# A change to a kernel

A Trainium2 kernel in Tile. Each change is traced through the code before it is run; then its result is given, and at the end why.

## The inputs

From the reference program:

~~~python
D_MODEL = 1024
BATCH = 1
SEQ = 256
DEPTH = 2
CHUNK = 128
N_SGU_GROUPS = 8
SGU_WIDTH = D_MODEL
SGU_GROUP = SGU_WIDTH // N_SGU_GROUPS
DIFF_HEAD_DIM = 64
N_DIFF_HEADS = D_MODEL // (2 * DIFF_HEAD_DIM)
DIFF_QK_WIDTH = N_DIFF_HEADS * 2 * DIFF_HEAD_DIM
DIFF_V_WIDTH = N_DIFF_HEADS * 2 * DIFF_HEAD_DIM
Q_BLOCK = 128
ROPE_THETA = 10000.0
N_BRANCH = 2
IN_WIDTH = 2 * SGU_WIDTH + 2 * DIFF_QK_WIDTH + DIFF_V_WIDTH + N_BRANCH * D_MODEL
SPLITS = [SGU_WIDTH, 2 * SGU_WIDTH, 2 * SGU_WIDTH + DIFF_QK_WIDTH,
          2 * SGU_WIDTH + 2 * DIFF_QK_WIDTH,
          2 * SGU_WIDTH + 2 * DIFF_QK_WIDTH + DIFF_V_WIDTH]
D_FF = 2816
ALPHA = (2.0 * DEPTH) ** 0.25
BETA = (8.0 * DEPTH) ** -0.25
LN_EPS = 1e-5
DEPTH_2 = 1
GRID_W = 64
CTX_LEN = 256
NA_HEADS = 8
NA_HEAD_DIM = 64
NA_WIN_ROWS = 8
NA_WIN_COLS = 16
GLA_HEADS = 4
GLA_DK = 64
GLA_DV = 128
GLA_GATE_RANK = 16
GLA_GATE_TAU = 16.0
GLA_LOG_ALPHA_MIN = -1.0
GLA_CHUNK = 64
N_MOD = 6
NORM_EPS = 1e-6
def setup_inputs(seed=0):
    out = dict(first_inputs(seed))
    for name, value in second_inputs(seed + 1).items():
        if name != "x":
            out[name + "_2"] = value
    return out
def setup_inputs(seed=0):
    import zlib
    import numpy as np
    out = dict(_drawn_inputs(seed))
    spreads = {}
    factors = {'gate_b': 8.0,
     'sgu_ln_g': 8.0,
     'sgu_ln_b': 8.0,
     'sgu_b': 8.0,
     'lam': 3.629,
     'diff_ln_g': 8.0,
     'b_mod_2': 2.829,
     'norm1_g_2': 5.413,
     'norm2_g_2': 3.695,
     'na_q_norm_g_2': 8.0,
     'na_k_norm_g_2': 8.0,
     'na_rpb_2': 8.0,
     'gla_norm_g_2': 8.0}
    for name, (base, spread) in spreads.items():
        noise = np.random.default_rng([zlib.crc32(name.encode()), seed]).standard_normal(out[name].shape)
        drawn = base * np.exp(spread * noise) if base else spread * noise
        out[name] = __import__('jax').numpy.asarray(drawn.astype(out[name].dtype))
    for name, factor in factors.items():
        out[name] = (out[name] * factor).astype(out[name].dtype)
    return out
~~~

## The kernel

This version passes the check below. Parts that the changes do not touch are left out, as marked.

~~~python
import math
from contextlib import ExitStack
import numpy as np
import concourse.bass as bass
import concourse.tile as tile
from concourse import mybir
from concourse._compat import with_exitstack
F32 = mybir.dt.float32
F32R = mybir.dt.float32r
BF16 = mybir.dt.bfloat16
I32 = mybir.dt.int32
AF = mybir.ActivationFunctionType
ALU = mybir.AluOpType
AX = mybir.AxisListType
PSUM = bass.MemoryType.PSUM
D = 1024
DEPTH = 2
D_FF = 2816
ALPHA = (2.0 * DEPTH) ** 0.25
LN_EPS = 1e-5
B2 = 2.5
MV = 0.3
MA = 0.1
MP = 0.2
HB = 5
BL = 0.6
NSLOT = 8
NRAW = 4
P = 128
def lam_init(layer):
    return 0.8 - 0.6 * math.exp(-0.3 * layer)
def block512(src, idx, c0, pieces=None, nk=8):
    pieces = pieces or [(src, c0, 512)]
    return [[(idx, 2 * i + j, pieces) for j in range(2)] for i in range(nk // 2)]
def rows1024(src, idx, k):
    return [(idx, k, [(src, 0, 512)]), (idx, k, [(src, 512, 512)])]
class Group:
    tiles = (0, 1)
    def __init__(self, name, slots, entries, first, last, parts=1):
        self.name, self.slots, self.entries = name, slots, entries
        self.first, self.last, self.parts = first, last, parts
def pair(name, blocks, parts=1):
    slots, entries = [], []
    for b, bl in enumerate(blocks):
        for s in bl:
            slots.append(s)
            entries.append([(s[0][1], b), (s[1][1], b)])
    return Group(name, slots, entries, True, True, parts)
def ffn_groups(ix, w1="ffn_w1", w3="ffn_w3", w2="ffn_w2"):
    out = []
    for j in range(5):
        out.append(pair("gu", [block512(w1, ix, 512 * j), block512(w3, ix, 512 * j)], 1 if j == 0 else 2))
    out.append(pair("gu5", [block512(None, ix, 0, [(w1, 2560, 256), (w3, 2560, 256)])]))
    cuts = [0, 4, 8, 14, 22]
    for a, b in zip(cuts, cuts[1:]):
        out.append(Group("w2", [rows1024(w2, ix, k) for k in range(a, b)],
                         [[(k, 0), (k, 1)] for k in range(a, b)], a == 0, b == 22))
    return out
def wide(name, src, ix, c0, parts=2):
    return pair(name, [block512(src, ix, c0), block512(src, ix, c0 + 512)], parts)
def mixer_groups(l):
    i = (l,)
    return [
        wide("q", "w_in", i, 2048, 1), wide("k", "w_in", i, 3072), wide("val", "w_in", i, 4096),
        wide("u", "w_in", i, 0), wide("v", "w_in", i, 1024),
        wide("gate0", "w_in", i, 5120), wide("wbA", "w_branch", (l, 0), 0),
        wide("gate1", "w_in", i, 6144), wide("wbB", "w_branch", (l, 1), 0, 1),
        wide("wout", "w_out", i, 0, 1),
    ]
def second_groups():
    i = (0,)
    w = "w_in_2"
    def tall(name, src):
        return Group(name, [rows1024(src, i, k) for k in range(4)], [[(k, 0), (k, 1)] for k in range(4)], True, True)
    out = [
# ... lines 76 to 83 left out
        g.tiles = (2, 3, 0, 1)
    return out
def stages():
    out = []
    for l in range(DEPTH):
        out += [("ffn", l, 0, ffn_groups((l, 0))), ("mixer", l, 0, mixer_groups(l)),
                ("ffn", l, 1, ffn_groups((l, 1)))]
    out += [("second", 0, 0, second_groups()),
            ("ffn2", 0, 0, ffn_groups((0,), "w_ffn_gate_2", "w_ffn_up_2", "w_ffn_down_2"))]
    return out
def pack_weights(inputs, groups):
    slots = [s for g in groups for s in g.slots]
    out = np.empty((len(slots), P, 1024), np.float32)
    for n, s in enumerate(slots):
        for j, (idx, k, pieces) in enumerate(s):
            c = 512 * j
            for src, c0, w in pieces:
                out[n, :, c:c + w] = inputs[src][idx][k * P:(k + 1) * P, c0:c0 + w]
                c += w
    return out
# ... lines 104 to 117 left out
    same = j // 64 == i // 64
# ... lines 119 to 123 left out
def bias_layout(rpb):
    q, k = np.arange(256)[:, None], np.arange(256)[None, :]
    cq, ck = q % 64, k % 64
    start = np.clip(cq - 8, 0, 48)
    inside = (ck >= start) & (ck < start + 16)
    b = rpb[:, k // 64 - q // 64 + 7, np.clip(ck - cq, -15, 15) + 15]
    b = np.where(inside[None], b, np.float32(-1e30))
    return np.ascontiguousarray(b.reshape(2, 4, 2, P, 256).transpose(2, 0, 3, 1, 4))
KINDS = {AF.Silu: "silu", AF.Gelu: "gelu", AF.Exp: "exp", AF.Tanh: "exp", AF.Ln: "ln"}
class Emitter:
    def __init__(self, nc):
        self.nc = nc
        self.now = 0.0
        self.dve_t = 0.0
        self.act_t = 0.0
        self.dma_t = 0.0
        self.held = 0
        self.tasks = []
        self.table = None
        self.current = None
        self.locks = {}
        self.fill = None
    def _n(self, ap):
        n = 1
        for d in ap.shape[1:]:
            n *= d
        return n
    def V(self, fn, out, n=None):
        n = n if n is not None else self._n(out)
        self.dve_t = max(self.dve_t, self.now) + 0.08 + n / 960.0
        fn()
        return self.dve_t + MV
    def tt(self, out, a, b, op):
        return self.V(lambda: self.nc.vector.tensor_tensor(out=out, in0=a, in1=b, op=op), out)
    def stt(self, out, a, s, b, op0, op1, accum=None):
        kw = {"accum_out": accum} if accum is not None else {}
        return self.V(lambda: self.nc.vector.scalar_tensor_tensor(
            out=out, in0=a, scalar=s, in1=b, op0=op0, op1=op1, **kw), out)
    def ts(self, out, a, s1, op0, s2=None, op1=None):
        kw = {"op1": op1} if op1 is not None else {}
        return self.V(lambda: self.nc.vector.tensor_scalar(
            out=out, in0=a, scalar1=s1, scalar2=s2, op0=op0, **kw), out)
    def vcopy(self, out, a):
        return self.V(lambda: self.nc.vector.tensor_copy(out, a), out)
    def A(self, out, a, func, **kw):
        n = self._n(out)
        kind = KINDS.get(func)
        if kind and kind != self.table:
            self.act_t = max(self.act_t, self.now) + 1.3
            self.table = kind
        self.act_t = max(self.act_t, self.now) + 0.2 + n / 1200.0
        self.nc.scalar.activation(out=out, in_=a, func=func, **kw)
        return self.act_t + MA
    def acopy(self, out, a):
        n = self._n(out)
        self.act_t = max(self.act_t, self.now) + 0.2 + n / 1200.0
        self.nc.scalar.copy(out=out, in_=a)
        return self.act_t + MA
    def mm(self, out, lhsT, rhs, start, stop, passes=1):
        n = self._n(out)
        self.now += (max(n, 64) / 2400.0 + 0.0025) * passes
        self.nc.tensor.matmul(out, lhsT=lhsT, rhs=rhs, start=start, stop=stop)
        return self.now + MP
    def transpose(self, out, a, ident):
        self.now += 0.11
        self.nc.tensor.transpose(out, a, ident)
        return self.now + MP
    def spawn(self, gen):
        self.tasks.append([0.0, gen])
    def _ready(self, w):
        return w() if callable(w) else w <= self.now
    def par(self, *gens):
        left = [len(gens)]
        def run(g):
            yield from g
            left[0] -= 1
        at = next((i + 1 for i, task in enumerate(self.tasks) if task is self.current), len(self.tasks))
        self.tasks[at:at] = [[0.0, run(g)] for g in gens]
        yield lambda: left[0] == 0
# ... lines 203 to 215 left out
    def step(self):
        self.run_tasks()
        if self.fill:
            self.fill()
    def wait(self, cond, what=""):
        n = 0
        while not cond():
            self.step()
            if cond():
                return
            self.now += 0.2
            n += 1
            assert n < 5000, ("stuck", what)
    def drain(self):
        self.wait(lambda: not self.tasks, "drain")
    def lock(self, name, items):
        self.locks[name] = [(0.0, i) for i in items]
    def _free(self, name):
        return [f for f in self.locks[name] if f[0] <= self.now]
    def _take(self, name):
        f = min(self._free(name), key=lambda f: f[0])
        self.locks[name].remove(f)
        return f[1]
    def acquire(self, name):
        yield lambda: bool(self._free(name))
        return self._take(name)
    def acquire2(self, name):
        yield lambda: len(self._free(name)) >= 2
        return self._take(name), self._take(name)
    def release(self, name, item, at=0.0):
        self.locks[name].append((at, item))
@with_exitstack
def block_kernel(ctx, tc, ins, out, nstages=None):
    nc = tc.nc
    ctx.enter_context(tc.manual_schedule())
    E = Emitter(nc)
    sb = ctx.enter_context(tc.tile_pool(name="sb", bufs=1))
    pp = ctx.enter_context(tc.tile_pool(name="pp", bufs=1, space=PSUM))
    uid = [0]
    def T(shape, dt=F32, tag=None):
        uid[0] += 1
        nm = f"t{uid[0]}"
        return sb.tile(shape, dt, name=nm, tag=tag or nm)
# ... lines 259 to 265 left out
    S = {"dma": 0, "split": 0, "use": 0, "step": 0}
# ... lines 267 to 276 left out
    def load_next():
        n = S["dma"]
        nc.sync.dma_start(out=raw[n % NRAW], in_=ins["w"][n])
        E.dma_t = max(E.dma_t, E.now) + 1.46
        raw_at[n] = E.dma_t + 2.0
        S["dma"] += 1
# ... lines 283 to 286 left out
        hi, lo = slot[:2]
        r = raw[n % NRAW]
        E.act_t = max(E.act_t, raw_at[n])
        e = E.acopy(hi, r)
        E.dve_t = max(E.dve_t, e)
# ... lines 292 to 295 left out
    def consumed(n):
        slot = held.pop(n)
        if slot[2] is not None and extra[slot[2]] == "retiring":
            extra[slot[2]] = "gone"
        else:
            free.append(slot)
    def join(key, hi, lo):
        assert extra.get(key, "gone") == "gone"
        extra[key] = "in"
        free.append((hi, lo, key))
    def retire(*keys):
        for key in keys:
            if extra.get(key, "gone") == "in":
                mine = [s for s in free if s[2] == key]
                if mine:
                    free.remove(mine[0])
                extra[key] = "gone" if mine else "retiring"
    def gone(key):
        return extra.get(key, "gone") == "gone"
    def can_split():
        return S["split"] < nslots and bool(free)
    def fill():
        while can_split() and raw_at[S["split"]] < E.now + 0.5:
            ahead = (first_step[S["split"]] - S["step"]) * 1.29
            lim = B2 if ahead < HB else (BL if E.held == 0 else 0.0)
            if max(E.dve_t, E.act_t) >= E.now + lim:
                break
            split_next()
    E.fill = fill
    mm = [pp.tile([P, 2, 512], F32, name=f"mm{t}") for t in range(2)]
    mmfree = [True, True]
    E.lock("tr", [pp.tile([P, 512], F32, name=f"tr{i}") for i in range(2)])
    sm_tile = pp.tile([P, 2, 512], F32, name="sm")
    E.lock("sm", [sm_tile])
    ident = T([P, P])
    nc.scalar.dma_start(out=ident, in_=ins["ident"])
    identb = T([P, P], BF16)
    maskb = T([P, P], BF16)
    nc.gpsimd.memset(maskb, 0.0)
    nc.gpsimd.affine_select(out=maskb, in_=maskb, pattern=[[-1, P]], compare_op=ALU.is_ge, fill=-1e30,
                            base=0, channel_multiplier=1)
    def bload(dst, src1d, n=D):
        nc.gpsimd.dma_start(out=dst, in_=src1d.unsqueeze(0).to_broadcast([P, n]))
    inv = T([P, 1])
    nc.gpsimd.memset(inv, -1.0 / D)
    x = [T([P, D]) for _ in range(2)]
    xT = [(T([P, 8, P], F32R), T([P, 8, P], F32R)) for _ in range(2)]
    xready = [0, 0]
    xhalf = [set(), set()]
# ... lines 345 to 348 left out
    def tab_task(*srcs, wait=0.0):
        d = {}
        def go():
            yield E.now + wait
            for i, src in enumerate(srcs):
                d[i] = yield from E.acquire("tab")
                bload(d[i], src)
        E.spawn(go())
        return d
    def tab_done(d, *which):
        for i in which:
            E.release("tab", d[i])
    def big(i, shape, dt=F32):
        assert gone(f"big{i}")
        return T(shape, dt, tag=f"big{i}")
    def join_big(*which):
        for i in which:
            a = big(i, [P, 2, 1024], F32R)
            join(f"big{i}", a[:, 0], a[:, 1])
    def join_h2(j):
        join(f"h2_{j}", T([P, 1024], F32R, f"h2_{2 * j}"), T([P, 1024], F32R, f"h2_{2 * j + 1}"))
    def rsqrt(v, y, t, eps, scale=None):
        one_col = v.shape[-1] == 1
        def square():
            if one_col:
                E.stt(t, y, y, v, ALU.mult, ALU.mult)
            else:
                E.tt(t, y, y, ALU.mult)
                E.tt(t, t, v, ALU.mult)
        if scale is None:
            E.ts(v, v, eps, ALU.add)
        else:
            E.ts(v, v, scale, ALU.mult, eps, ALU.add)
        E.ts(t.bitcast(I32), v.bitcast(I32), 1, ALU.logical_shift_right)
        E.ts(y.bitcast(I32), t.bitcast(I32), -1, ALU.mult, -553440320, ALU.add)
        square()
        E.stt(y, t, 1.66063108, y, ALU.subtract, ALU.mult)
        square()
        E.stt(t, t, -2.25160819, t, ALU.add, ALU.mult)
        E.stt(y, t, 2.28137177, y, ALU.add, ALU.mult)
        E.dve_t += 1.0
        return E.dve_t + 0.1
    def transpose4(src, hi, lo, w=4, scale=None):
        tr = yield from E.acquire("tr")
        for i in range(w):
            e = E.transpose(tr[:, i * P:(i + 1) * P], src[:, i * P:(i + 1) * P], ident)
        yield e
        trv = tr[:, :w * P].rearrange("p (k n) -> p k n", n=P)
        if scale is None:
            E.acopy(hi, trv)
        else:
            E.A(hi, trv, AF.Identity, scale=scale)
        yield E.act_t - 0.2
        if scale is None:
            e = E.tt(lo, trv, hi.bitcast(F32), ALU.subtract)
        else:
            e = E.stt(lo, trv, scale, hi.bitcast(F32), ALU.mult, ALU.subtract)
        E.release("tr", tr, e)
        return e
    def layernorm(y, dst, g, b, s, junk):
        halves = [slice(512 * h, 512 * h + 512) for h in range(2)]
        e = E.stt(s[:, 2:3], s[:, 0:1], s[:, 1:2], inv, ALU.add, ALU.mult)
        E.dve_t += 0.1
        yield e
        E.A(junk, y, AF.Square, bias=s[:, 2:3], accum_out=s[:, 3:4])
        e = E.act_t
        for c in halves:
            E.stt(y[:, c], y[:, c], s[:, 2:3], g[:, c], ALU.add, ALU.mult)
        yield e
        rsqrt(s[:, 3:4], s[:, 4:5], s[:, 5:6], LN_EPS, 1.0 / D)
        return [E.stt(dst[:, c], y[:, c], s[:, 4:5], b[:, c], ALU.mult, ALU.add) for c in halves]
    def residual_ln(t, tg, ti, final, after=None):
# ... lines 421 to 428 left out
        mmfree[t] = True
        ends = yield from layernorm(y, x[t], g, b, s, x[t])
        def half(h, e):
            c = slice(512 * h, 512 * h + 512)
            k = slice(4 * h, 4 * h + 4)
            yield e
            if final:
                nc.scalar.dma_start(out=out[0, t * P:(t + 1) * P, c], in_=x[t][:, c])
            elif after is None:
                yield from transpose4(x[t][:, c], xT[t][0][:, k], xT[t][1][:, k])
                xdone(t, h)
        yield from E.par(*[half(h, e) for h, e in enumerate(ends)])
        E.held -= 1
        E.release("tmp", y)
        E.release("stat", s)
        if t == 1:
            tab_done(tg, ti, ti + 1)
        if after is not None:
            yield from after(t)
    def merge_half(t, h, y, e, flags):
        yield e
        k = slice(4 * h, 4 * h + 4)
        yield from transpose4(y[:, 512 * h:512 * h + 512], xT[t][0][:, k], xT[t][1][:, k], scale=0.5)
        flags["m"][t] = 8 if flags["m"][t] else 4
    def xdone(t, h):
        xhalf[t].add(h)
        xready[t] = 8 if len(xhalf[t]) == 2 else 4 if 0 in xhalf[t] else 0
    def xreset(t):
        xhalf[t].clear()
        xready[t] = 0
    def run_group(g, lhs, ready, evac, width=None, mark=None):
        tiles = g.tiles
# ... lines 461 to 507 left out
    def xT_lhs(t):
        return [lambda k: xT[t][0][:, k], lambda k: xT[t][1][:, k]]
    def x_ready(t):
        return xready[t]
    def ffn(groups, scale, tail, joins=True):
        hT = [None] * 6
        E.lock("half", [T([P, 512], tag=f"hx{i}") for i in range(4)])
# ... lines 515 to 534 left out
        def h_lhs(t):
            n = slice(t * P, t * P + P)
            return [lambda k: hT[k // 4][:, 0, k % 4, n], lambda k: hT[k // 4][:, 1, k % 4, n]]
# ... lines 538 to 544 left out
                def ev(t):
                    xreset(t)
                    return tail(t)
# ... lines 548 to 576 left out
    def mixer(l, groups, final=False, before_second=False):
        E.lock("ex", [T([P, 2, 256], tag=f"hx{i}") for i in range(3)])
        qT = big(0, [P, 2, 8, P])
        kT = big(1, [P, 8, 256])
        M = {}
        def lazy(i):
            yield lambda: gone(f"big{i}")
            if i not in M:
                M[i] = big(i, [P, 2, D])
            return M[i]
        th0 = [T([P, D], tag=f"b5{c}") for c in "ab"]
        hT2 = []
        F = {n: [0, 0] for n in ("q", "k", "val", "ha", "hb", "m", "o", "hbgo", "sgu")}
# ... lines 590 to 626 left out
        def evac_val(t):
            val = yield from lazy(2)
            for h in range(2):
                e = E.acopy(val[:, t, 512 * h:512 * h + 512], mm[t][:, h])
            mmfree[t] = True
            yield e
            F["val"][t] = 1
        heads = [(t, h) for t in range(2) for h in range(8)]
        ss = [None, None]
        def att_worker():
            while heads:
                t, h = heads.pop(0)
                yield lambda: F["q"][t] and all(F["k"][:t + 1]) and all(F["val"][:t + 1])
                if h == 0:
                    ss[t] = yield from E.acquire("stat")
                nk = P * (t + 1)
                s = yield from E.acquire("sm")
                for m in range(2):
                    r = slice(64 * m, 64 * m + 64)
                    E.mm(s[:, m, :nk], qT[r, t, h], kT[r, h, :nk], True, False, 4)
                for m in range(2):
                    e = E.mm(s[:, m, nk - P:nk], identb, maskb, False, True)
                yield e
                z = yield from E.acquire("zs")
                e = E.V(lambda: nc.vector.tensor_reduce(out=z[:, 0:2], in_=s[:, :, :nk], axis=AX.X, op=ALU.max,
                                                        negate=True), None, 2 * nk)
                yield e
                ex = yield from E.acquire("ex")
                for m in range(2):
                    e = E.A(ex[:, m, :nk], s[:, m, :nk], AF.Exp, bias=z[:, m:m + 1], accum_out=z[:, 2 + m:3 + m])
                E.release("sm", s, e)
                yield e
                E.V(lambda: nc.vector.reciprocal(out=z[:, 4:6], in_=z[:, 2:4]), None, 2)
                E.ts(ex[:, 1, :nk], ex[:, 1, :nk], z[:, 5:6], ALU.mult, neglam[:, l:l + 1], ALU.mult)
                e = E.stt(ex[:, 0, :nk], ex[:, 0, :nk], z[:, 4:5], ex[:, 1, :nk], ALU.mult, ALU.add)
                E.release("zs", z)
                yield e
# ... lines 664 to 695 left out
        def evac_u(t):
            u = yield from lazy(4)
            for h in range(2):
                e = E.A(u[:, t, 512 * h:512 * h + 512], mm[t][:, h], AF.Gelu)
            mmfree[t] = True
            yield e
# ... lines 702 to 738 left out
        def evac_gate(i, t):
            dst = th0[t] if i == 0 else M[4][:, t]
            yield lambda: 2 + i in tg
            for h in range(2):
                c = slice(512 * h, 512 * h + 512)
                e = E.tt(dst[:, c], mm[t][:, h], tg[2 + i][:, c], ALU.add)
                yield e
                E.A(dst[:, c], dst[:, c], AF.Tanh, scale=0.5)
            mmfree[t] = True
            if t == 1:
                tab_done(tg, 2 + i)
        def evac_a(t):
            F["hbgo"][t] = 1
            for h in range(2):
                c = slice(512 * h, 512 * h + 512)
                e = E.stt(th0[t][:, c], th0[t][:, c], 1.0, mm[t][:, h], ALU.add, ALU.mult)
            mmfree[t] = True
            yield e
        def evac_b(t):
            y = yield from E.acquire("tmp")
            for h in range(2):
                c = slice(512 * h, 512 * h + 512)
                E.stt(y[:, c], M[4][:, t, c], 1.0, mm[t][:, h], ALU.add, ALU.mult)
                e = E.tt(y[:, c], y[:, c], th0[t][:, c], ALU.add)
            mmfree[t] = True
            E.held += 1
            yield from E.par(*[merge_half(t, h, y, e - 0.6 + 0.6 * h, F) for h in range(2)])
            E.held -= 1
            E.release("tmp", y)
        def evac_out(t):
            xreset(t)
            yield from residual_ln(t, tg, 4, final)
        def h2_lhs(t):
            return [lambda k: hT2[t][0][:, k], lambda k: hT2[t][1][:, k]]
# ... lines 773 to 780 left out
        def last_joins():
            yield lambda: F["m"] == [8, 8]
            join_big(3, 4)
            if not before_second:
                join_h2(0)
                join_h2(1)
        E.spawn(last_joins())
        for gr in groups:
# ... lines 789 to 795 left out
            else:
                run_group(gr, xT_lhs, x_ready, ev[gr.name])
    modv = T([P, 64])
    gains = T([P, 3, 8])
    bmod = T([P, 48])
    ng = T([P, 2, 8])
    qkg = T([P, 3])
    wlr = (T([P, 8, 32], F32R), T([P, 8, 32], F32R))
    zl = T([P, P])
    lrT = T([64, P])
    one = T([P, 1])
    B = {}
    def mod_stage(i):
        first = {0: 0, 2: 16, 3: 32}[i]
        w = T([P, D], tag="b5b")
        vec = [T([P, D], tag="sguw")]
        if i == 0:
            nc.gpsimd.dma_start(out=bmod, in_=ins["bmod"])
            nc.gpsimd.dma_start(out=ng, in_=ins["ng"])
            nc.gpsimd.dma_start(out=qkg, in_=ins["qkg"])
            nc.gpsimd.memset(zl, 0.0)
            nc.gpsimd.memset(zl[:, 32:33], 1.0)
            nc.gpsimd.memset(one, 1.0)
        def go():
            yield E.now + (10.0 if i else 40.0)
            if i == 0:
                vec.append((yield from E.acquire("tab")))
            for v, a in enumerate(vec):
                bload(a, ins["cc"][v])
            yield E.now + 8.0
            for a in vec:
                E.A(a, a, AF.Silu)
            for n in range(16):
                nc.gpsimd.dma_start(out=w, in_=ins["wmodT"][first + n])
                yield E.now + 8.0
                if i == 0:
                    y = yield from E.acquire("tmp")
                    E.stt(y, w, 1.0, vec[1], ALU.mult, ALU.mult, accum=modv[:, 48 + n:49 + n])
                    E.release("tmp", y)
                E.stt(w, w, 1.0, vec[0], ALU.mult, ALU.mult, accum=modv[:, first + n:first + n + 1])
            if i == 0:
                E.release("tab", vec[1])
        E.spawn(go())
    def mod_chain(src, hi, lo, gain, shift, done, hold=0):
        E.held += hold
        xn = yield from E.acquire("tmp")
        s = yield from E.acquire("stat")
        e = E.A(xn, src, AF.Square, accum_out=s[:, 0:1])
        yield e
        rsqrt(s[:, 0:1], s[:, 1:2], s[:, 2:3], 1e-6, 1.0 / D)
        ends = [E.ts(xn[:, 512 * h:512 * h + 512], src[:, 512 * h:512 * h + 512], s[:, 1:2], ALU.mult)
                for h in range(2)]
        def half(h):
            c = slice(512 * h, 512 * h + 512)
            yield ends[h]
            tr = yield from E.acquire("tr")
            for i in range(4):
                e = E.transpose(tr[:, i * P:(i + 1) * P], xn[:, 512 * h + i * P:512 * h + (i + 1) * P], ident)
            yield e
            for i in range(4):
                k = 4 * h + i
                E.A(hi[:, k], tr[:, i * P:(i + 1) * P], AF.Identity, scale=gain[:, k:k + 1], bias=shift[:, k:k + 1])
            yield E.act_t - 0.2
            for i in range(4):
                k = 4 * h + i
                E.ts(xn[:, k * P:(k + 1) * P], tr[:, i * P:(i + 1) * P], gain[:, k:k + 1], ALU.mult,
                     shift[:, k:k + 1], ALU.add)
            e = E.tt(lo[:, 4 * h:4 * h + 4], xn[:, c].rearrange("p (k n) -> p k n", n=P),
                     hi[:, 4 * h:4 * h + 4].bitcast(F32), ALU.subtract)
            E.release("tr", tr, e)
            done(h)
        yield from E.par(half(0), half(1))
        E.held -= hold
        E.release("tmp", xn)
        E.release("stat", s)
    hcready = [0, 0]
    def second_prologue():
# ... lines 873 to 876 left out
        B["chunk"] = T([P, 2])
        nc.gpsimd.dma_start(out=B["tri"], in_=ins["tri"])
        nc.gpsimd.dma_start(out=B["rope2"], in_=ins["rope2"].rearrange("(t p) a c -> p t a c", p=P))
        nc.gpsimd.dma_start(out=B["chunk"], in_=ins["chunk"])
        def go():
            yield E.now + 10.0
            E.tt(modv[:, 0:48], modv[:, 0:48], bmod, ALU.add)
            E.tt(modv[:, 48:64], modv[:, 48:64], bmod[:, 0:16], ALU.add)
            for j, c in enumerate((8, 56, 32)):
                E.stt(gains[:, j], modv[:, c:c + 8], 1.0, ng[:, j // 2], ALU.add, ALU.mult)
            E.ts(qkg[:, 0:1], qkg[:, 0:1], 0.125, ALU.mult)
            E.ts(qkg[:, 2:3], qkg[:, 2:3], 0.5, ALU.mult)
            y = yield from E.acquire("tmp")
            for j in range(2):
                nc.gpsimd.dma_start(out=y, in_=ins["ctx"][0, j * P:(j + 1) * P])
                yield E.now + 6.0
                def done(h, j=j):
                    hcready[j] += 4
                yield from mod_chain(y, hc[j][0], hc[j][1], gains[:, 1], modv[:, 48:56], done)
            nc.gpsimd.dma_start(out=y[:, 0:256], in_=ins["wlr"].rearrange("p k c -> p (k c)"))
            yield E.now + 6.0
            yv = y[:, 0:256].rearrange("p (k c) -> p k c", c=32)
            e = E.acopy(wlr[0], yv)
            yield e
            e = E.tt(wlr[1], yv, wlr[0].bitcast(F32), ALU.subtract)
            E.release("tmp", y)
            yield e
            B["wlr"] = 1
        E.spawn(go())
        def after(t):
            def done(h):
                xdone(t, h)
            yield from mod_chain(x[t], xT[t][0], xT[t][1], gains[:, 0], modv[:, 0:8], done)
        return after
    def second(groups, final):
        hc, tri, rope2, chunk = B["hc"], B["tri"], B["rope2"], B["chunk"]
        smt = sm_tile
        E.release("tr", smt[:, 0])
        E.release("tr", smt[:, 1])
        E.lock("half", [T([P, 512], tag=f"hx{i}") for i in range(4)])
        kT = big(0, [P, 4, 512])
        vna = big(1, [P, 4, 512])
        qo = big(2, [P, 2048])
        qT = qo[:, 0:1024].rearrange("p (g n) -> p g n", n=256)
        ona = qo[:, 1024:2048].rearrange("p (t n) -> p t n", n=512)
        wab = ona[0:33, 0]
# ... lines 923 to 930 left out
        N = {n: [0] * 4 for n in ("la", "z", "g", "k", "q", "o", "ogla", "ona", "m")}
        G = {"ctx": 0, "hc": 0, "lr": 0, "u": 0, "scan": 0, "att": 0, "bm": {}}
        nc.gpsimd.dma_start(out=wab, in_=ins["wab"])
        def h_lhs(i):
            tl = xT[i] if i < 2 else hc[i - 2]
            return [lambda k: tl[0][:, k], lambda k: tl[1][:, k]]
        def h_ready(i):
            return xready[i] if i < 2 else hcready[i - 2]
# ... lines 939 to 964 left out
        def lr_task(i):
            yield lambda: h_ready(i) == 8 and "wlr" in B
            b = yield from E.acquire("tr")
            tl = xT[i] if i < 2 else hc[i - 2]
            for k in range(8):
                for j, (xi, wi) in enumerate(((0, 0), (0, 1), (1, 0))):
                    e = E.mm(b[:, 0:32], tl[xi][:, k], wlr[wi][:, k], k == 0 and j == 0, k == 7 and j == 2)
            yield e
            yield from E.acquire("zl")
            e = E.acopy(zl[:, 0:32], b[:, 0:32])
            yield e
            e = E.transpose(b[:, P:2 * P], zl, ident)
            yield e
            e = E.acopy(lrT[0:33], b[0:33, P:2 * P])
            yield e
            e = E.mm(b, lrT[0:33], wab, True, True, 4)
            E.release("zl", 0)
            yield e
            e = E.acopy(la[:, i], b)
            E.release("tr", b, e)
            yield e
            N["z"][i] = 1
            G["lr"] += 1
        def gate_task(i):
            yield lambda: N["z"][i] and N["z"][i + 1]
            y = yield from E.acquire("tmp")
            z = la[:, i:i + 2].rearrange("p t n -> p (t n)")
            E.A(y, z, AF.Abs)
            E.A(y, y, AF.Exp, scale=-1.0)
            e = E.A(y, y, AF.Ln, bias=one)
            yield e
            E.stt(z, z, 0.0, y, ALU.min, ALU.subtract)
            e = E.ts(z, z, 1.0 / 16.0, ALU.mult, -1.0, ALU.max)
            E.release("tmp", y)
            yield e
            N["la"][i] = N["la"][i + 1] = 1
        E.lock("zl", [0])
        def evac_g(i):
            ps = mm[i % 2]
            e = E.acopy(vg[:, i], ps[:, 1])
            if i >= 2:
                e = E.acopy(kc[:, i - 2], ps[:, 0, 0:256])
            else:
                b = yield from E.acquire("half")
                x3 = ps[:, 0].rearrange("p (g c) -> p g c", c=64)
                x5 = ps[:, 0].rearrange("p (g a s d) -> p g a s d", a=2, s=2, d=16)
                b5 = b.rearrange("p (g a s d) -> p g a s d", a=2, s=2, d=16)
                C = rope2[:, i, 0].unsqueeze(1).to_broadcast([P, 8, 64])
                Sn = rope2[:, i, 1].rearrange("p (a s d) -> p a s d", a=2, s=2)
                E.tt(kq[:, i].rearrange("p (g c) -> p g c", c=64), x3, C, ALU.mult)
                for s in range(2):
                    E.tt(b5[:, :, :, s], x5[:, :, :, 1 - s],
                         Sn[:, :, s].unsqueeze(1).to_broadcast([P, 8, 2, 16]), ALU.mult)
                e = E.tt(kq[:, i], kq[:, i], b, ALU.add)
                E.release("half", b)
            mmfree[i % 2] = True
            yield e
            N["g"][i] = 1
        def dirs(a):
            return a.rearrange("p (r h d) -> p r h d", r=2, d=64)
        def heads_of(a):
            return a.rearrange("p (h r d) -> p h r d", r=2, d=64)
# ... lines 1027 to 1169 left out
        def gla_out():
# ... lines 1171 to 1205 left out
            E.release("stat", s)
        def norm_heads(ps, gain, dst):
            sq = yield from E.acquire("half")
            kn = yield from E.acquire("half")
# ... lines 1210 to 1219 left out
            return e, kn, gain, dst
        def norm_out(e, kn, gain, dst):
            yield e
            tr = yield from E.acquire("tr")
            for i in range(4):
                e = E.transpose(tr[:, i * P:(i + 1) * P], kn[:, i * P:(i + 1) * P], ident)
            yield e
            E.release("half", kn)
            e = E.A(dst, tr.rearrange("p (g n) -> p g n", n=P), AF.Identity, scale=gain)
            E.release("tr", tr, e)
            yield e
        def evac_kv(i):
            ps = mm[i % 2]
            E.acopy(vna[:, i], ps[:, 1])
            r = yield from norm_heads(ps[:, 0], qkg[:, 1:2], kT[:, :, i * P:(i + 1) * P])
            mmfree[i % 2] = True
            yield from norm_out(*r)
            N["k"][i] = 1
        def evac_qo(t):
            ps = mm[t]
            yield lambda: G["ctx"]
            e = E.A(sil[:, t], ps[:, 1], AF.Tanh, scale=0.5)
            r = yield from norm_heads(ps[:, 0], qkg[:, 0:1], qT[:, :, t * P:(t + 1) * P])
            E.stt(sil[:, t], sil[:, t], 1.0, ps[:, 1], ALU.add, ALU.mult)
            mmfree[t] = True
            yield from norm_out(*r)
            N["q"][t] = 1
# ... lines 1247 to 1284 left out
        def na_out():
            yield lambda: N["o"][0] == 8 and N["o"][1] == 8
            on = big(0, [P, 2, 2, 4, P], F32R)
            B["on"] = on
            for t in range(2):
                yield from transpose4(ona[:, t], on[:, 0, t], on[:, 1, t])
                N["ona"][t] = 4
        def evac_ma(t):
            yield lambda: G["scan"]
            B["tha", t] = T([P, D], tag=f"b5{'ab'[t]}")
            for h in range(2):
                e = E.A(B["tha", t][:, 512 * h:512 * h + 512], mm[t][:, h], AF.Tanh, scale=0.5)
            mmfree[t] = True
            yield e
        def evac_mb(t):
            yield lambda: G["att"]
            B["thb", t] = T([P, D], tag=f"h2_{t}")
            for h in range(2):
                e = E.A(B["thb", t][:, 512 * h:512 * h + 512], mm[t][:, h], AF.Tanh, scale=0.5)
            mmfree[t] = True
            yield e
        def evac_brg(t):
            d = B["thb", t]
            for h in range(2):
                c = slice(512 * h, 512 * h + 512)
                e = E.stt(d[:, c], d[:, c], 1.0, mm[t][:, h], ALU.add, ALU.mult)
            mmfree[t] = True
            yield e
        def evac_brn(t):
            y = yield from E.acquire("tmp")
            d = B["thb", t]
            for h in range(2):
                c = slice(512 * h, 512 * h + 512)
                E.stt(y[:, c], B["tha", t][:, c], 1.0, mm[t][:, h], ALU.add, ALU.mult)
                e = E.tt(y[:, c], y[:, c], d[:, c], ALU.add)
            mmfree[t] = True
            E.held += 1
            yield from E.par(*[merge_half(t, h, y, e - 0.6 + 0.6 * h, N) for h in range(2)])
            E.held -= 1
            E.release("tmp", y)
        def residual_gate(t, i, last):
            yield lambda: 4 + i in tabd
            y = yield from E.acquire("tmp")
            for h in range(2):
                c = slice(512 * h, 512 * h + 512)
                E.tt(y[:, c], mm[t][:, h], tabd[4 + i][:, c], ALU.mult)
                e = E.tt(x[t][:, c], x[t][:, c], y[:, c], ALU.add)
                if last:
                    yield e
                    nc.scalar.dma_start(out=out[0, t * P:(t + 1) * P, c], in_=x[t][:, c])
            mmfree[t] = True
            E.release("tmp", y)
        def evac_out(t):
            xreset(t)
            yield from residual_gate(t, 0, final)
            def done(h):
                xdone(t, h)
            yield from mod_chain(x[t], xT[t][0], xT[t][1], gains[:, 2], modv[:, 24:32], done, 1)
        def o_lhs(n):
            def lhs(t):
                return [lambda k: B[n][:, 0, t, k], lambda k: B[n][:, 1, t, k]]
            return lhs
        def last_joins():
            yield lambda: N["m"][:2] == [8, 8]
            join_big(3, 4)
            join_h2(1)
# ... lines 1351 to 1390 left out
    def first_xT(t):
        yield (3.5, 9.0)[t]
        for h in range(2):
            yield from transpose4(x[t][:, 512 * h:512 * h + 512], xT[t][0][:, 4 * h:4 * h + 4],
                                  xT[t][1][:, 4 * h:4 * h + 4])
            xdone(t, h)
# ... lines 1397 to 1401 left out
        final = i == len(st) - 1
# ... lines 1403 to 1420 left out
def prepare(inputs, st):
# ... lines 1422 to 1433 left out
    a["qkg"] = c(np.stack([np.tile(inputs["na_q_norm_g_2"][0], 2), np.tile(inputs["na_k_norm_g_2"][0], 2),
# ... lines 1435 to 1443 left out
def kernel(**inputs):
# ... lines 1445 to 1449 left out
    ins = {k: nc.dram_tensor(f"in_{k}", v.shape, mybir.dt.from_np(v.dtype), kind="ExternalInput").ap()
           for k, v in arrays.items()}
    out = nc.dram_tensor("out_x", (1, 256, D), F32, kind="ExternalOutput").ap()
# ... lines 1453 to 1457 left out
~~~

## The check

Each version is built for the chip and then run in the instruction-level simulator with its race detector on. The run must end, and the outputs must be finite and agree with the reference within bounds. A version can fail by a data race, a semaphore race, a deadlock, NaN or inf, wrong values, a read of memory that it has not written, or a refusal by the build. The simulator fills memory that was never written with NaN and refuses most reads of bytes that still belong to an earlier tile. Tile gives a tile its slot at its first write; tiles of one tag take their slots in the order in which the code first writes them, while other ready work may be reordered; a deadlock over slots is found when the kernel is built. The race detector takes semaphore waits and drains, with what follows from them, as order. Queue order serves between TensorE's matmuls and transposes, except in the row-tile case below; on another engine it does not order a compute instruction's write after an earlier compute instruction's read, whatever the distance. It also counts as data races, when nothing orders them, two engines on one PSUM bank and 32-partition quadrant, reads included; two matmuls from different row tiles of one tiling mode into one bank and quadrant; and two Pool instructions in which different Q7 cores both read or both write the same 16 partitions, the cores being counted from each operand's start partition. A wait on an engine's compute instruction covers its earlier compute instructions. Most reads of SBUF or PSUM bytes last written under another tensor's name are refused, padding included.

## Change 1, to the kernel above

~~~diff
--- before.py
+++ after.py
@@ -18,12 +18,14 @@
 D_FF = 2816
 ALPHA = (2.0 * DEPTH) ** 0.25
 LN_EPS = 1e-5
-B2 = 2.5
+B2 = 3
 MV = 0.3
 MA = 0.1
 MP = 0.2
+AS = 0.06
+AB = 0.1
 HB = 5
-BL = 0.6
+BL = 0.9
 NSLOT = 8
 NRAW = 4
 P = 128
@@ -41,10 +43,13 @@
         self.first, self.last, self.parts = first, last, parts
 def pair(name, blocks, parts=1):
     slots, entries = [], []
-    for b, bl in enumerate(blocks):
-        for s in bl:
-            slots.append(s)
-            entries.append([(s[0][1], b), (s[1][1], b)])
+    order = [(b, i) for b in range(len(blocks)) for i in range(len(blocks[b]))]
+    if parts == 1:
+        order.sort(key=lambda o: o[1] // 2)
+    for b, i in order:
+        s = blocks[b][i]
+        slots.append(s)
+        entries.append([(s[0][1], b), (s[1][1], b)])
     return Group(name, slots, entries, True, True, parts)
 def ffn_groups(ix, w1="ffn_w1", w3="ffn_w3", w2="ffn_w2"):
     out = []
@@ -165,23 +170,25 @@
             out=out, in0=a, scalar1=s1, scalar2=s2, op0=op0, **kw), out)
     def vcopy(self, out, a):
         return self.V(lambda: self.nc.vector.tensor_copy(out, a), out)
+    def act_cost(self, out, a, kw):
+        more = sum(k == "accum_out" or not isinstance(v, (int, float)) for k, v in kw.items())
+        return (AS if a.space == PSUM else AB) + 0.093 * more + self._n(out) / 1200.0
     def A(self, out, a, func, **kw):
-        n = self._n(out)
         kind = KINDS.get(func)
         if kind and kind != self.table:
             self.act_t = max(self.act_t, self.now) + 1.3
             self.table = kind
-        self.act_t = max(self.act_t, self.now) + 0.2 + n / 1200.0
+        self.act_t = max(self.act_t, self.now) + self.act_cost(out, a, kw)
         self.nc.scalar.activation(out=out, in_=a, func=func, **kw)
         return self.act_t + MA
     def acopy(self, out, a):
-        n = self._n(out)
-        self.act_t = max(self.act_t, self.now) + 0.2 + n / 1200.0
+        self.act_t = max(self.act_t, self.now) + self.act_cost(out, a, {})
         self.nc.scalar.copy(out=out, in_=a)
         return self.act_t + MA
     def mm(self, out, lhsT, rhs, start, stop, passes=1):
         n = self._n(out)
-        self.now += (max(n, 64) / 2400.0 + 0.0025) * passes
+        load = self._n(lhsT) / 1200.0
+        self.now += 2 * max(n / 1200.0, load) + 0.004 if passes == 4 else max(n / 2400.0, load) + 0.0025
         self.nc.tensor.matmul(out, lhsT=lhsT, rhs=rhs, start=start, stop=stop)
         return self.now + MP
     def transpose(self, out, a, ident):
@@ -325,8 +332,8 @@
     mm = [pp.tile([P, 2, 512], F32, name=f"mm{t}") for t in range(2)]
     mmfree = [True, True]
     E.lock("tr", [pp.tile([P, 512], F32, name=f"tr{i}") for i in range(2)])
-    sm_tile = pp.tile([P, 2, 512], F32, name="sm")
-    E.lock("sm", [sm_tile])
+    sm_tiles = [pp.tile([P, 512], F32, name=f"sm{i}") for i in range(2)]
+    E.lock("sm", [sm_tiles])
     ident = T([P, P])
     nc.scalar.dma_start(out=ident, in_=ins["ident"])
     identb = T([P, P], BF16)
@@ -367,7 +374,7 @@
             join(f"big{i}", a[:, 0], a[:, 1])
     def join_h2(j):
         join(f"h2_{j}", T([P, 1024], F32R, f"h2_{2 * j}"), T([P, 1024], F32R, f"h2_{2 * j + 1}"))
-    def rsqrt(v, y, t, eps, scale=None):
+    def rsqrt(v, y, t, eps, scale=None, plus=None):
         one_col = v.shape[-1] == 1
         def square():
             if one_col:
@@ -375,8 +382,8 @@
             else:
                 E.tt(t, y, y, ALU.mult)
                 E.tt(t, t, v, ALU.mult)
-        if scale is None:
-            E.ts(v, v, eps, ALU.add)
+        if plus is not None:
+            E.stt(v, v, eps, plus, ALU.add, ALU.add)
         else:
             E.ts(v, v, scale, ALU.mult, eps, ALU.add)
         E.ts(t.bitcast(I32), v.bitcast(I32), 1, ALU.logical_shift_right)
@@ -435,7 +442,8 @@
             if final:
                 nc.scalar.dma_start(out=out[0, t * P:(t + 1) * P, c], in_=x[t][:, c])
             elif after is None:
-                yield from transpose4(x[t][:, c], xT[t][0][:, k], xT[t][1][:, k])
+                e = yield from transpose4(x[t][:, c], xT[t][0][:, k], xT[t][1][:, k])
+                yield e
                 xdone(t, h)
         yield from E.par(*[half(h, e) for h, e in enumerate(ends)])
         E.held -= 1
@@ -448,7 +456,8 @@
     def merge_half(t, h, y, e, flags):
         yield e
         k = slice(4 * h, 4 * h + 4)
-        yield from transpose4(y[:, 512 * h:512 * h + 512], xT[t][0][:, k], xT[t][1][:, k], scale=0.5)
+        e = yield from transpose4(y[:, 512 * h:512 * h + 512], xT[t][0][:, k], xT[t][1][:, k], scale=0.5)
+        yield e
         flags["m"][t] = 8 if flags["m"][t] else 4
     def xdone(t, h):
         xhalf[t].add(h)
@@ -643,17 +652,17 @@
                 s = yield from E.acquire("sm")
                 for m in range(2):
                     r = slice(64 * m, 64 * m + 64)
-                    E.mm(s[:, m, :nk], qT[r, t, h], kT[r, h, :nk], True, False, 4)
+                    E.mm(s[m][:, :nk], qT[r, t, h], kT[r, h, :nk], True, False, 4)
+                    e = E.mm(s[m][:, nk - P:nk], identb, maskb, False, True)
+                yield e
+                z = yield from E.acquire("zs")
                 for m in range(2):
-                    e = E.mm(s[:, m, nk - P:nk], identb, maskb, False, True)
-                yield e
-                z = yield from E.acquire("zs")
-                e = E.V(lambda: nc.vector.tensor_reduce(out=z[:, 0:2], in_=s[:, :, :nk], axis=AX.X, op=ALU.max,
-                                                        negate=True), None, 2 * nk)
+                    e = E.V(lambda: nc.vector.tensor_reduce(out=z[:, m:m + 1], in_=s[m][:, :nk], axis=AX.X,
+                                                            op=ALU.max, negate=True), None, nk)
                 yield e
                 ex = yield from E.acquire("ex")
                 for m in range(2):
-                    e = E.A(ex[:, m, :nk], s[:, m, :nk], AF.Exp, bias=z[:, m:m + 1], accum_out=z[:, 2 + m:3 + m])
+                    e = E.A(ex[:, m, :nk], s[m][:, :nk], AF.Exp, bias=z[:, m:m + 1], accum_out=z[:, 2 + m:3 + m])
                 E.release("sm", s, e)
                 yield e
                 E.V(lambda: nc.vector.reciprocal(out=z[:, 4:6], in_=z[:, 2:4]), None, 2)
@@ -801,7 +810,6 @@
     ng = T([P, 2, 8])
     qkg = T([P, 3])
     wlr = (T([P, 8, 32], F32R), T([P, 8, 32], F32R))
-    zl = T([P, P])
     lrT = T([64, P])
     one = T([P, 1])
     B = {}
@@ -813,8 +821,7 @@
             nc.gpsimd.dma_start(out=bmod, in_=ins["bmod"])
             nc.gpsimd.dma_start(out=ng, in_=ins["ng"])
             nc.gpsimd.dma_start(out=qkg, in_=ins["qkg"])
-            nc.gpsimd.memset(zl, 0.0)
-            nc.gpsimd.memset(zl[:, 32:33], 1.0)
+            nc.gpsimd.memset(lrT[32:33], 1.0)
             nc.gpsimd.memset(one, 1.0)
         def go():
             yield E.now + (10.0 if i else 40.0)
@@ -836,17 +843,21 @@
             if i == 0:
                 E.release("tab", vec[1])
         E.spawn(go())
-    def mod_chain(src, hi, lo, gain, shift, done, hold=0):
+    def mod_chain(src, hi, lo, gain, shift, done, hold=0, ends=(0.0, 0.0)):
         E.held += hold
         xn = yield from E.acquire("tmp")
         s = yield from E.acquire("stat")
-        e = E.A(xn, src, AF.Square, accum_out=s[:, 0:1])
+        for h in range(2):
+            yield ends[h]
+            c = slice(512 * h, 512 * h + 512)
+            e = E.A(xn[:, c], src[:, c], AF.Square, accum_out=s[:, h:h + 1])
         yield e
-        rsqrt(s[:, 0:1], s[:, 1:2], s[:, 2:3], 1e-6, 1.0 / D)
-        ends = [E.ts(xn[:, 512 * h:512 * h + 512], src[:, 512 * h:512 * h + 512], s[:, 1:2], ALU.mult)
+        rsqrt(s[:, 0:1], s[:, 2:3], s[:, 3:4], 1e-6 * D, plus=s[:, 1:2])
+        ends = [E.ts(xn[:, 512 * h:512 * h + 512], src[:, 512 * h:512 * h + 512], s[:, 2:3], ALU.mult)
                 for h in range(2)]
         def half(h):
             c = slice(512 * h, 512 * h + 512)
+            k4 = slice(4 * h, 4 * h + 4)
             yield ends[h]
             tr = yield from E.acquire("tr")
             for i in range(4):
@@ -854,15 +865,14 @@
             yield e
             for i in range(4):
                 k = 4 * h + i
-                E.A(hi[:, k], tr[:, i * P:(i + 1) * P], AF.Identity, scale=gain[:, k:k + 1], bias=shift[:, k:k + 1])
-            yield E.act_t - 0.2
-            for i in range(4):
-                k = 4 * h + i
-                E.ts(xn[:, k * P:(k + 1) * P], tr[:, i * P:(i + 1) * P], gain[:, k:k + 1], ALU.mult,
-                     shift[:, k:k + 1], ALU.add)
-            e = E.tt(lo[:, 4 * h:4 * h + 4], xn[:, c].rearrange("p (k n) -> p k n", n=P),
-                     hi[:, 4 * h:4 * h + 4].bitcast(F32), ALU.subtract)
+                e = E.A(xn[:, k * P:(k + 1) * P], tr[:, i * P:(i + 1) * P], AF.Identity, scale=gain[:, k:k + 1],
+                        bias=shift[:, k:k + 1])
             E.release("tr", tr, e)
+            xv = xn[:, c].rearrange("p (k n) -> p k n", n=P)
+            yield E.act_t - 0.1
+            E.vcopy(hi[:, k4], xv)
+            e = E.tt(lo[:, k4], xv, hi[:, k4].bitcast(F32), ALU.subtract)
+            yield e
             done(h)
         yield from E.par(half(0), half(1))
         E.held -= hold
@@ -884,6 +894,7 @@
             E.tt(modv[:, 48:64], modv[:, 48:64], bmod[:, 0:16], ALU.add)
             for j, c in enumerate((8, 56, 32)):
                 E.stt(gains[:, j], modv[:, c:c + 8], 1.0, ng[:, j // 2], ALU.add, ALU.mult)
+            E.ts(gains, gains, D ** 0.5, ALU.mult)
             E.ts(qkg[:, 0:1], qkg[:, 0:1], 0.125, ALU.mult)
             E.ts(qkg[:, 2:3], qkg[:, 2:3], 0.5, ALU.mult)
             y = yield from E.acquire("tmp")
@@ -910,9 +921,8 @@
         return after
     def second(groups, final):
         hc, tri, rope2, chunk = B["hc"], B["tri"], B["rope2"], B["chunk"]
-        smt = sm_tile
-        E.release("tr", smt[:, 0])
-        E.release("tr", smt[:, 1])
+        for a in sm_tiles:
+            E.release("tr", a)
         E.lock("half", [T([P, 512], tag=f"hx{i}") for i in range(4)])
         kT = big(0, [P, 4, 512])
         vna = big(1, [P, 4, 512])
@@ -968,17 +978,13 @@
             tl = xT[i] if i < 2 else hc[i - 2]
             for k in range(8):
                 for j, (xi, wi) in enumerate(((0, 0), (0, 1), (1, 0))):
-                    e = E.mm(b[:, 0:32], tl[xi][:, k], wlr[wi][:, k], k == 0 and j == 0, k == 7 and j == 2)
-            yield e
-            yield from E.acquire("zl")
-            e = E.acopy(zl[:, 0:32], b[:, 0:32])
-            yield e
-            e = E.transpose(b[:, P:2 * P], zl, ident)
-            yield e
-            e = E.acopy(lrT[0:33], b[0:33, P:2 * P])
+                    e = E.mm(b[0:32, 0:P], wlr[wi][:, k], tl[xi][:, k], k == 0 and j == 0, k == 7 and j == 2)
+            yield e
+            yield from E.acquire("lrT")
+            e = E.acopy(lrT[0:32], b[0:32, 0:P])
             yield e
             e = E.mm(b, lrT[0:33], wab, True, True, 4)
-            E.release("zl", 0)
+            E.release("lrT", 0, e)
             yield e
             e = E.acopy(la[:, i], b)
             E.release("tr", b, e)
@@ -998,7 +1004,7 @@
             E.release("tmp", y)
             yield e
             N["la"][i] = N["la"][i + 1] = 1
-        E.lock("zl", [0])
+        E.lock("lrT", [0])
         def evac_g(i):
             ps = mm[i % 2]
             e = E.acopy(vg[:, i], ps[:, 1])
@@ -1325,6 +1331,7 @@
         def residual_gate(t, i, last):
             yield lambda: 4 + i in tabd
             y = yield from E.acquire("tmp")
+            ends = []
             for h in range(2):
                 c = slice(512 * h, 512 * h + 512)
                 E.tt(y[:, c], mm[t][:, h], tabd[4 + i][:, c], ALU.mult)
@@ -1332,14 +1339,16 @@
                 if last:
                     yield e
                     nc.scalar.dma_start(out=out[0, t * P:(t + 1) * P, c], in_=x[t][:, c])
+                ends.append(e)
             mmfree[t] = True
             E.release("tmp", y)
+            return ends
         def evac_out(t):
             xreset(t)
-            yield from residual_gate(t, 0, final)
+            ends = yield from residual_gate(t, 0, final)
             def done(h):
                 xdone(t, h)
-            yield from mod_chain(x[t], xT[t][0], xT[t][1], gains[:, 2], modv[:, 24:32], done, 1)
+            yield from mod_chain(x[t], xT[t][0], xT[t][1], gains[:, 2], modv[:, 24:32], done, 1, ends)
         def o_lhs(n):
             def lhs(t):
                 return [lambda k: B[n][:, 0, t, k], lambda k: B[n][:, 1, t, k]]
~~~

### Trace

1. Hunks in order.
- Constants `B2`, `BL`, `AS`, `AB`: emitter time estimates.
- `pair`: slot order for `parts == 1` groups.
- `act_cost`, `A`, `acopy`, `mm`: estimates; new read `a.space`.
- `sm_tile` [P,2,512] becomes two one-bank PSUM tiles `sm0`, `sm1`.
- `rsqrt`: `plus` operand; the `scale is None` branch goes.
- `residual_ln.half`, `merge_half`: an extra `yield e`.
- `att_worker`: matmul order, reduce per `m`, `s[m]`.
- `zl` removed; Pool memset of `lrT[32:33]`.
- `mod_chain`: two Squares, stat columns 0 to 3, `xn` rewritten by ScalarE, `hi` written by `vcopy`.
- `gains` times `D ** 0.5`.
- `second`: `sm_tiles` join lock "tr".
- `lr_task`: operands swapped, output `b[0:32, 0:P]`, lock "lrT".
- `residual_gate` returns `ends`; `evac_out` passes them.

2. Estimates. They move the order of emission, while Tile places the semaphores. `act_cost` adds 0.093 per pointer operand or `accum_out`; `scale=0.5` adds nothing. `a.space` is an attribute that no printed old line uses, so a build error there is neither shown nor excluded. run_tasks, split_next and run_group are partly left out. Can a new emission order hand a locked buffer to two tasks? `_take` removes the item from `self.locks[name]` and only `release` returns it, so ownership does not depend on the estimates.

3. `pair`. For two `block512` blocks, `order` is (0,0)..(0,3),(1,0)..(1,3). The stable sort on `i // 2` gives (0,0),(0,1),(1,0),(1,1),(0,2),(0,3),(1,2),(1,3). The k pairs become b0: 0,1 and 2,3; b1: 0,1 and 2,3; b0: 4,5 and 6,7; b1: 4,5 and 6,7. `slots` and `entries` are appended together and `pack_weights` walks `g.slots`, so data and labels match. Within each b, k=0 is still first and k=7 last, and `mm[t][:, b]` is 512 fp32, one bank per b, so a start on b1 clears only its own bank. The single-block "gu5" keeps its order. The start and stop flags and readiness test sit in run_group, left out.

4. PSUM space. `mm` 2×2 banks, `tr` 2, `sm0` and `sm1` 1 each: 8 of 8 banks. `E.lock("sm", [sm_tiles])` holds one item, the list, so `s[m]` is a tile. In `second` each [P,512] tile is released into "tr", the shape `tr[:, i*P:(i+1)*P]` expects. Left-out uses of `smt` cannot be judged.

5. `att_worker`, row tiles. For m=0, `qT[0:64]` and `kT[0:64]` write `sm0` with start; the mask matmul `identb`, `maskb` (K=128) adds into `sm0[:, nk-P:nk]`. For m=1, rows 64..127 write `sm1`, then the mask adds into `sm1`. Do two row tiles of one tiling mode share a bank? Row tile 0 writes only `sm0`, row tile 64 only `sm1`, on every head. The mask matmul uses the full 128 rows, another tiling mode, for which the check accepts queue order; the Trainium skill, "TensorE: Matmul & The Clock Gate", states that matmuls start and end in program order. For t=0, nk=128 and the mask covers columns 0..127; for t=1, nk=256 and it covers 128..255. Both ranges were just written by the start matmul, so the bits are set and it accumulates.

6. `att_worker`, readers. VectorE reduces `s[0]` into `z[:,0:1]` and `s[1]` into `z[:,1:2]`. `Exp` on `s[0]` needs `z[:,0:1]` and may now overlap the reduce of `s[1]`, which is in the other bank. `Exp` on `s[1]` needs `z[:,1:2]`, written by the only VectorE reader of that bank, so no bank sees two engines.

7. `rsqrt` callers. With `plus=None` the code runs `E.ts(v, v, scale, ALU.mult, eps, ALU.add)`, which needs a scale. `layernorm` passes `1.0 / D`; `mod_chain` passes `plus`. Other callers lie in gla_out, norm_heads and hb_task, partly left out.

8. `mod_chain` arithmetic. `s[:,0]` and `s[:,1]` hold the sums of squares of the two halves. `E.stt(v, v, eps, plus, add, add)` gives S0 + 1e-6·1024 + S1 = D·(mean + 1e-6). Its inverse root is the old value over 32. `gains` are multiplied by `D ** 0.5` = 32 after the three `stt` writes and before any `mod_chain`, all three of whose callers use `gains[:, j]`. `shift` is added after the scale and is untouched. Columns are v=0, plus=1, y=2, t=3, all distinct; `layernorm` uses up to column 5 of the same lock's tiles. The integer seed acts on the bit pattern, and a factor 2^10 shifts the exponent by an even count, so accuracy holds.

9. `mod_chain` buffers. In `half(0)` four transposes read `xn[:, 0:512]` into `tr`; ScalarE then writes `xn[:, k*128:(k+1)*128]` for k=0..3 from `tr`; `half(1)` does k=4..7. Each write follows a TensorE read of the same `xn` bytes, and depends on the transposes through `tr`, so a wait orders it. `tr` now has ScalarE as sole reader. `vcopy` writes F32R `hi` from fp32 SBUF on VectorE, an SBUF destination of 4 bytes per element; `lo = xv - hi` is a same-engine read after write that Tile tracks on the tile. `src` is only read.

10. `lrT`. The old path made row 32 ones from `zl[:, 32:33]`. Now `memset(lrT[32:33], 1.0)` writes [1,128] at start partition 32, a quadrant start, once, in `mod_stage(0)`, before `second`. Rows 0..31 come from `acopy(lrT[0:32], b[0:32, 0:P])`. The matmul reads `lrT[0:33]`, all written under that name; rows 33..63 are never read.

11. Pool neighbours. The next Pool instruction is `memset(one, 1.0)` on 128 partitions. Do different cores write the same 16 partitions? Counted from the start partition, core 0 writes partition 32 of `lrT`, while core 2 writes partitions 32..47 of `one`. These are different tensors at different bytes, and no other Pool instruction touches `lrT`. The Trainium skill, "GPSIMD Engine Reference", places the hazard in one core reading what another wrote. The check's wording does not name bytes, so a report here stays possible.

12. `lr_task` matmuls. `lhsT = wlr[wi][:, k]` is [128,32] F32R, `rhs = tl[xi][:, k]` is [128,128] F32R, output [32,128] at partition 0: the transpose of the old product. There are 24 matmuls, start at k=0, j=0. The following `E.mm(b, lrT[0:33], wab, True, True)` overwrites `b` after the copy that read it, and waits on that copy through `lrT`. The next task's copy into `lrT` is emitted after that matmul because of the lock. Whether float32r with 32 stationary columns has a further restriction, the Trainium skill does not say.

13. `residual_gate`. `ends` holds two floats, valid for `_ready`; the default `(0.0, 0.0)` is ready at once. They affect pacing only.

14. Weighing. No printed line yields a fault certain on every schedule. Possible ones, by order met: a build error from `a.space`, a scale-less `rsqrt` caller or the 32-column float32r operand; then a Pool report on `lrT[32:33]`. The riskiest new access is that memset, whose bytes only ScalarE's neighbouring-row copy and the matmul `E.mm(b, lrT[0:33], wab, ...)` approach, both tracked on `lrT`. The forecast is a pass.

Verdict before the run: it passes the check (chance of passing: 64 in 100).

### Result

The version passed the check.

## Why change 1 passed

A near version failed with a data race:

~~~text
PsumBankConflict: PSUM bank conflict (core 0): PE WRITE(sm0_87) and the earlier PE WRITE(sm0_87) both use PSUM bank 6, partitions 0-31, and nothing orders them: the earlier instruction is PE instruction #1172 and engine PE is only synchronized with PE instructions through #1114. PSUM collision: two Tensor Engine matmuls from different row tiles (stationary operands at SBUF partitions 0 and 64, tiling mode 64x128) write the same PSUM bank quadrant (partitions 0-127 and 0-127) without ordering. The PE array runs different row tiles of one tiling mode concurrently; on trn2 this is NRT error 1004 (PSUM_COLLISION) at 4 or more fp32 columns per matmul and silently wrong sums at 1-2 columns.
[cut]
~~~

From that version to this one (the hunks that bear on the fault; one other is left out):

~~~diff
--- before.py
+++ after.py
@@ -335,11 +334,11 @@
     E.lock("tr", [pp.tile([P, 512], F32, name=f"tr{i}") for i in range(2)])
     sm_tiles = [pp.tile([P, 512], F32, name=f"sm{i}") for i in range(2)]
-    E.lock("sm", [a.rearrange("p (m n) -> p m n", m=2) for a in sm_tiles])
+    E.lock("sm", [sm_tiles])
     ident = T([P, P])
     nc.scalar.dma_start(out=ident, in_=ins["ident"])
     identb = T([P, P], BF16)
-    maskb = T([P, 2, P], BF16)
+    maskb = T([P, P], BF16)
     nc.gpsimd.memset(maskb, 0.0)
-    nc.gpsimd.affine_select(out=maskb, in_=maskb, pattern=[[0, 2], [-1, P]], compare_op=ALU.is_ge, fill=-1e30,
+    nc.gpsimd.affine_select(out=maskb, in_=maskb, pattern=[[-1, P]], compare_op=ALU.is_ge, fill=-1e30,
                             base=0, channel_multiplier=1)
     def bload(dst, src1d, n=D):
@@ -652,20 +651,17 @@
                 nk = P * (t + 1)
                 s = yield from E.acquire("sm")
-                if t:
-                    for m in range(2):
-                        r = slice(64 * m, 64 * m + 64)
-                        E.mm(s[:, m, :P], qT[r, t, h], kT[r, h, :P], True, True, 4)
-                E.mm(s[:, :, nk - P:nk], identb, maskb, True, False)
                 for m in range(2):
                     r = slice(64 * m, 64 * m + 64)
-                    e = E.mm(s[:, m, nk - P:nk], qT[r, t, h], kT[r, h, nk - P:nk], False, m == 1, 4)
+                    E.mm(s[m][:, :nk], qT[r, t, h], kT[r, h, :nk], True, False, 4)
+                    e = E.mm(s[m][:, nk - P:nk], identb, maskb, False, True)
                 yield e
                 z = yield from E.acquire("zs")
-                e = E.V(lambda: nc.vector.tensor_reduce(out=z[:, 0:2], in_=s[:, :, :nk], axis=AX.X, op=ALU.max,
-                                                        negate=True), None, 2 * nk)
+                for m in range(2):
+                    e = E.V(lambda: nc.vector.tensor_reduce(out=z[:, m:m + 1], in_=s[m][:, :nk], axis=AX.X,
+                                                            op=ALU.max, negate=True), None, nk)
                 yield e
                 ex = yield from E.acquire("ex")
                 for m in range(2):
-                    e = E.A(ex[:, m, :nk], s[:, m, :nk], AF.Exp, bias=z[:, m:m + 1], accum_out=z[:, 2 + m:3 + m])
+                    e = E.A(ex[:, m, :nk], s[m][:, :nk], AF.Exp, bias=z[:, m:m + 1], accum_out=z[:, 2 + m:3 + m])
                 E.release("sm", s, e)
                 yield e
~~~

The riskiest place is the pair of K=64 score matmuls in `att_worker`. `qT[r, t, h]` starts at SBUF partition 0 for m=0 and 64 for m=1: two row tiles of one tiling mode. The message and the Trainium skill, "PSUM — Partial Sum Buffer", state the same rule: different row tiles of one tiling mode must not write one bank and quadrant unordered, and queue order does not serve.

`E.lock("sm", [sm_tiles])` hands out both one-bank tiles as a single item, and `s[m][:, :nk]` sends rows 0..63 to `sm0` and rows 64..127 to `sm1` on every head. The mask matmul shares each bank but uses all 128 rows, another mode, where the check accepts queue order. The earlier kernel had the same separation, since `s[:, m]` of a [P, 2, 512] tile is one 2 KiB bank per m.

The near version locked `a.rearrange("p (m n) -> p m n", m=2)`, so m=0 took columns from 0 and m=1 from 256 of one bank. Its message names two PE writes of `sm0_87` in bank 6, stationary partitions 0 and 64, mode 64x128; likely an m=0 and an m=1 score matmul. The pass is the simulator's; the chip was not run.

The trace in hindsight. Step 5 decided it: "Row tile 0 writes only `sm0`, row tile 64 only `sm1`". Step 14 misranked the risk by naming the `lrT[32:33]` memset; the near run puts it in step 5's bank split. The pass settles, for build and simulator only, the doubts on `a.space`, scale-less `rsqrt` callers, the 32-column float32r operand and the Pool report. Steps 2, 3, 4 and 7 rested partly on left-out lines (run_group, run_tasks, `smt` uses, other `rsqrt` callers), and step 10's "once, in `mod_stage(0)`, before `second`" on the left-out call of `mod_stage`.

To carry over. When a change re-tiles or re-views a PSUM buffer written by matmuls whose operands start at different SBUF partitions (here 0 and 64), map each row tile to its bank on every trip. Two row tiles of one tiling mode that write the same partition quadrant need separate banks, or a semaphore wait or an explicit drain between them.
